# Hybrid attention, RWKV and gated linear-recurrence mixer followed by a mixture-of-experts layer

A Trainium2 kernel in Tile, and a series of changes to it. Each change is traced through the code, then its result is given.

The kernel normalises and modulates x, then runs three mixer branches over 256 tokens of width 1024: an RWKV recurrence in two halves of four 128-row groups, stick-breaking attention over eight heads, and a gated linear recurrence in four pairs. Dense projections load weight columns into `raw`, split weights and activations into F32R high and low parts, and accumulate 24 matmuls in one PSUM tile of tag mm. The branches are gated and summed into acc, projected by w_out and added to x, after which 32 experts each gather up to 64 tokens by one-hot matmuls, with a conditional loop for experts that hold more. SBUF is carved into pools that open and close by phase, on a left and a right side. The scheduler derives all semaphores from the recorded accesses to each tile, and the slots of each tag bound how far loads run ahead.

## The inputs

The reference program's inputs, by name, type and shape:

~~~text
x: float32 [1, 256, 1024]
c: float32 [1, 1024]
w_ada: float32 [1, 1024, 6144]
b_ada: float32 [1, 6144]
norm_mix: float32 [1, 1024]
norm_moe: float32 [1, 1024]
norm_final: float32 [1024]
w_in: float32 [1, 1024, 11520]
conv_w: float32 [1, 4, 1024]
conv_b: float32 [1, 1024]
lru_wa: float32 [1, 16, 64, 64]
lru_ba: float32 [1, 1024]
lru_wx: float32 [1, 16, 64, 64]
lru_bx: float32 [1, 1024]
lru_lambda: float32 [1, 1024]
rw_mu: float32 [1, 3328]
rw_w0: float32 [1, 1024]
rw_w_up: float32 [1, 64, 1024]
rw_a0: float32 [1, 1024]
rw_a_up: float32 [1, 64, 1024]
rw_g_up: float32 [1, 128, 1024]
rw_k_k: float32 [1, 1024]
rw_k_a: float32 [1, 1024]
rw_r_k: float32 [1, 16, 64]
rw_lnx_w: float32 [1, 1024]
rw_lnx_b: float32 [1, 1024]
p_lru: float32 [1, 1024, 1024]
p_sb: float32 [1, 1024, 1024]
p_rwkv: float32 [1, 1024, 1024]
w_out: float32 [1, 1024, 1024]
w_router: float32 [1, 1024, 32]
b_router: float32 [1, 32]
w_gu: float32 [1, 32, 1024, 2048]
b_gu: float32 [1, 32, 2048]
w_down: float32 [1, 32, 1024, 1024]
b_down: float32 [1, 32, 1024]
~~~

## The kernel

This version passes the check below.

~~~python
import math
import numpy as np
import concourse.bass as bass
import concourse.bacc as _bacc
import concourse.tile as _tile
from concourse import mybir
from concourse.bass_utils import run_bass_kernel_spmd
F32 = mybir.dt.float32
F32R = mybir.dt.float32r
I32 = mybir.dt.int32
AF = mybir.ActivationFunctionType
ALU = mybir.AluOpType
AX = mybir.AxisListType
PS = bass.MemoryType.PSUM
DR = bass.MemoryType.DRAM
D = 1024
S = 256
KT = 8
NE = 32
TOPK = 4
SLOTS = 64
EPS = 1e-6
GN_EPS = 1e-5 * 64
KAPPA = math.exp(-0.5)
BIG = 3.0e38
OFF_LX, OFF_LG, OFF_Q, OFF_K, OFF_V = 0, 1024, 2048, 3072, 4096
OFF_RW = 5120
OFF_LORA = OFF_RW + 3072
OFF_GATE = OFF_RW + 3328
PACK = [("c", 8), ("b_ada", 48), ("norm_mix", 8), ("norm_moe", 8), ("conv_w", 32), ("conv_b", 8),
        ("lru_ba", 8), ("lru_bx", 8), ("lru_lambda", 8), ("rw_mu", 26), ("rw_w0", 8), ("rw_a0", 8),
        ("rw_k_k", 8), ("rw_k_a", 8), ("rw_r_k", 8), ("rw_lnx_w", 8), ("rw_lnx_b", 8)]
PCOL = {}
_n = 0
for _name, _w in PACK:
    PCOL[_name] = _n
    _n += _w
NPC = _n
def r32(ap):
    return ap.bitcast(F32)
def bcast(ap, pos, n):
    b = ap.unsqueeze(pos)
    shape = list(b.shape)
    shape[pos] = n
    return b.to_broadcast(shape)
class Pools:
    def __init__(self, tc):
        self.tc, self.open = tc, []
    def __call__(self, name, **kw):
        p = self.tc.alloc_tile_pool(name=name, **kw)
        self.open.append(p)
        return p
    def close(self, *pools):
        for p in pools:
            self.open.remove(p)
            p.release()
def body(tc, I, out, dbg=None, stop=None):
    pools = Pools(tc)
    trace(tc, pools, I, out, dbg, stop)
    pools.close(*reversed(pools.open))
def trace(tc, pools, I, out, dbg, stop):
    nc = tc.nc
    T, V, A, G, SY = nc.tensor, nc.vector, nc.scalar, nc.gpsimd, nc.sync
    dbg = dbg or {}
    def dump(name, ap):
        if name in dbg:
            SY.dma_start(dbg[name], ap)
    const = pools("const", bufs=1)
    psum = pools("psum", bufs=1, space=PS)
    dram = pools("dram", bufs=2, space=DR)
    mixer = pools("mixer", bufs=1)
    wpool = pools("wpool", bufs=1)
    start = pools("start", bufs=1, side="right")
    def ytile(name, dt=F32, tag=None):
        return mixer.tile([128, KT, S], dt, name=name, tag=tag or name, bufs=1)
    def ring_of(pool, tag, shape, bufs):
        def make(name, dt=F32):
            return pool.tile(list(shape), dt, name=name, tag=tag, bufs=bufs)
        return make
    pc = const.tile([128, NPC], F32, name="pc")
    SY.dma_start(pc, I["pc"])
    xn = start.tile([128, 2, D], F32, name="xn")
    SY.dma_start(xn, I["x"].rearrange("(a p) d -> p a d", p=128))
    def P(name, j=0, n=1):
        return pc[:, PCOL[name] + j:PCOL[name] + j + n]
    ident = const.tile([128, 128], F32, name="ident")
    onesq = const.tile([128, 128], F32, name="onesq")
    G.memset(onesq, 1.0)
    G.affine_select(ident, onesq, [[-1, 128]], ALU.is_equal, 0.0, base=0, channel_multiplier=1)
    epst = const.tile([128, 2], F32, name="epst")
    G.memset(epst[:, 0:1], EPS)
    G.memset(epst[:, 1:2], GN_EPS)
    NSP = 4
    def ada_src(col):
        return I["w_ada"].rearrange("(k p) n -> p k n", p=128)[:, :, col:col + 256]
    def load(src, col):
        t = wpool.tile([128, KT, 256], F32, name="raw", tag="raw", bufs=2)
        SY.dma_start(t, src.rearrange("(k p) n -> p k n", p=128)[:, :, col:col + 256])
        return t
    nsplit = [0]
    def split_w(raw, c, pool=None):
        src = raw[:, :, c * 128:c * 128 + 128]
        hi = wpool.tile([128, KT, 128], F32R, name="whi", tag="whi", bufs=NSP)
        lo = wpool.tile([128, KT, 128], F32R, name="wlo", tag="wlo", bufs=NSP)
        A.activation(hi, src, AF.Copy)
        nsplit[0] += 1
        eng = G if (nsplit[0] % 3 == 0 if pool is None else pool) else V
        eng.tensor_tensor(lo, src, r32(hi), ALU.subtract)
        return hi, lo
    def split_x(src, hi, lo):
        A.activation(hi, src, AF.Copy)
        V.tensor_tensor(lo, src, r32(hi), ALU.subtract)
    def mm3(ps, w, x, xs=slice(0, S), swap=False):
        n = 0
        for k in range(KT):
            for i, j in ((0, 0), (0, 1), (1, 0)):
                a, b = w[i][:, k], x[j][:, k, xs]
                if swap:
                    a, b = b, a
                T.matmul(ps, a, b, start=(n == 0), stop=(n == 3 * KT - 1))
                n += 1
    def pmm(name="mm"):
        return psum.tile([128, 512], F32, name=name, tag="mm", bufs=2)
    def proj(w, x):
        ps = pmm()[:, 0:S]
        mm3(ps, w, x)
        return ps
    def ptp(shape, name="tp"):
        return psum.tile(shape, F32, name=name, tag="tp", bufs=3)
    def pch(shape, name="ch"):
        return psum.tile(shape, F32, name=name, tag="ch", bufs=3)
    csil = const.tile([128, 8], F32, name="csil")
    A.activation(csil, P("c", 0, 8), AF.Sigmoid)
    V.tensor_tensor(csil, csil, P("c", 0, 8), ALU.mult)
    crep = const.tile([128, 8, 32], F32, name="crep")
    V.tensor_copy(crep, bcast(csil, 2, 32))
    quad = const.tile([128, 128], F32, name="quad")
    V.tensor_reduce(quad[:, 0:1], ident[:, 0:128:32], AX.X, ALU.add)
    V.tensor_copy(quad[:, 1:128], quad[:, 0:1].to_broadcast([128, 127]))
    def ada_part(raw):
        ps = ptp([128, 256], "adaps")
        for kk in range(0, KT, 4):
            for j in range(4):
                T.matmul(ps[32 * j:32 * j + 32], crep[:, kk + j, :], raw[:, kk + j], start=(kk == 0), stop=(kk == 4))
        r = const.tile([128, 256], F32, name="adarow", tag="adarow", bufs=2)
        V.tensor_copy(r, ps)
        return r
    def ada_cols(raw, col, dst):
        r = ada_part(raw)
        ps = ptp([128, 2], "adacol")
        for i in range(2):
            T.matmul(ps[:, i:i + 1], r[:, i * 128:i * 128 + 128], quad[:, 0:1], start=True, stop=True)
        V.tensor_tensor(dst, ps, P("b_ada", col // 128, 2), ALU.add)
    def row_bcast(cols, dst, pool, name):
        for q in range(2):
            ps = pch([128, 512], "rowbc")
            for i in range(4):
                dg = pool.tile([128, 128], F32, name=name, bufs=2)
                V.tensor_scalar(dg, ident, cols[:, q * 4 + i:q * 4 + i + 1], None, ALU.mult)
                T.matmul(ps[:, i * 128:i * 128 + 128], onesq, dg, start=True, stop=True)
            A.activation(dst[:, q * 512:q * 512 + 512], ps, AF.Copy)
    def rstd_of(src, n, name, pool):
        ss = const.tile([128, 2], F32, name=name)
        for t in range(2):
            junk = pool.tile([128, D], F32, name="sqjunk", tag="sqjunk", bufs=1)
            A.activation(junk, src[:, t], AF.Square, accum_out=ss[:, t:t + 1])
        A.activation(ss, ss, AF.Sqrt, bias=epst[:, 0:1], scale=1.0 / n)
        V.reciprocal(ss, ss)
        return ss
    adam = const.tile([128, 16], F32, name="adam")
    adaf = const.tile([128, 16], F32, name="adaf")
    adag = const.tile([128, 16], F32, name="adag")
    rs1 = rstd_of(xn, D, "rs1", start)
    for t in range(2):
        V.tensor_scalar(xn[:, t], xn[:, t], rs1[:, t:t + 1], None, ALU.mult)
    xnT = start.tile([128, KT, S], F32, name="xnT")
    for k in range(0, KT, 2):
        tp = ptp([128, 2, 2, 128])
        for kk in range(2):
            for t in range(2):
                T.transpose(tp[:, kk, t], xn[:, t, (k + kk) * 128:(k + kk + 1) * 128], ident)
        A.activation(xnT[:, k:k + 2].rearrange("p k s -> p (k s)"), tp.rearrange("p k t s -> p (k t s)"), AF.Copy)
    for i in range(8):
        raw = start.tile([128, KT, 256], F32, name="raw0", tag="raw0", bufs=6)
        SY.dma_start(raw, ada_src(i * 256))
        ada_cols(raw, i * 256, adam[:, 2 * i:2 * i + 2])
    A1 = const.tile([128, 8], F32, name="A1")
    V.scalar_tensor_tensor(A1, adam[:, 8:16], 1.0, P("norm_mix", 0, 8), ALU.add, ALU.mult)
    hhi = mixer.tile([128, KT, S], F32R, name="hhi")
    hlo = mixer.tile([128, KT, S], F32R, name="hlo")
    for k in range(KT):
        h32 = start.tile([128, S], F32, name="h32", tag="h32", bufs=3)
        V.tensor_scalar(h32, xnT[:, k], A1[:, k:k + 1], adam[:, k:k + 1], ALU.mult, ALU.add)
        A.activation(hhi[:, k], h32, AF.Copy)
        V.tensor_tensor(hlo[:, k], h32, r32(hhi[:, k]), ALU.subtract)
    dump("hT", r32(hhi))
    dump("hTl", r32(hlo))
    if stop == "h":
        return
    pools.close(start)
    rw = pools("rw", bufs=1, side="right")
    upw = mixer.tile([128, D], F32, name="upw")
    SY.dma_start(upw[0:64], I["rw_w_up"])
    SY.dma_start(upw[64:128], I["rw_a_up"])
    gup = mixer.tile([128, D], F32, name="gup")
    SY.dma_start(gup, I["rw_g_up"])
    gmask = mixer.tile([128, 128], F32, name="gmask")
    for hb in range(2):
        sl = slice(hb * 64, hb * 64 + 64)
        G.affine_select(gmask[sl, 0:64], onesq[sl, 0:64], [[1, 64]], ALU.is_gt, 0.0,
                        base=0, channel_multiplier=-1)
        G.affine_select(gmask[sl, 64:128], onesq[sl, 0:64], [[1, 64]], ALU.is_ge, 0.0,
                        base=0, channel_multiplier=-1)
    bones = mixer.tile([128, 128], F32, name="bones")
    G.memset(bones, 0.0)
    G.memset(bones[0:64, 0:64], 1.0)
    G.memset(bones[64:128, 64:128], 1.0)
    hsum = mixer.tile([128, 4, 8], F32, name="hsum")
    G.memset(hsum, 0.0)
    for c in range(4):
        for h in range(2):
            G.memset(hsum[h * 64:h * 64 + 64, c, 2 * c + h:2 * c + h + 1], 1.0)
    hexp = mixer.tile([8, 4, 128], F32, name="hexp")
    for c in range(4):
        tp = ptp([8, 128])
        T.transpose(tp, hsum[:, c, :], ident)
        V.tensor_copy(hexp[:, c, :], tp)
    smask = mixer.tile([128, 4, 64], F32, name="smask")
    G.memset(smask, 1.0)
    G.memset(smask[:, :, 0:1], 0.0)
    omu = mixer.tile([128, 26], F32, name="omu")
    V.tensor_scalar(omu, P("rw_mu", 0, 26), -1.0, 1.0, ALU.mult, ALU.add)
    oka = mixer.tile([128, 8], F32, name="oka")
    V.tensor_scalar(oka, P("rw_k_a", 0, 8), -1.0, 1.0, ALU.mult, ALU.add)
    w_in = I["w_in"]
    h2 = (hhi, hlo)
    def ch(ap):
        return ap.rearrange("p (c t) -> p c t", c=4)
    def mixed(ps, j, dst):
        A.activation(dst, ps, AF.Copy, scale=omu[:, j:j + 1])
        V.scalar_tensor_tensor(dst[:, 1:S], ps[:, 0:S - 1], P("rw_mu", j), dst[:, 1:S], ALU.mult, ALU.add)
    lora = mixer.tile([128, S], F32, name="lora")
    sgx = mixer.tile([128, S], F32, name="sgx")
    raw = load(w_in, OFF_LORA)
    mixed(proj(split_w(raw, 0), h2), 24, lora)
    A.activation(lora[0:64], lora[0:64], AF.Tanh)
    mixed(proj(split_w(raw, 1), h2), 25, sgx)
    A.activation(sgx, sgx, AF.Sigmoid)
    yc = ytile("yc")
    i1 = ring_of(rw, "i1", (128, S), 8)
    def rwkv_half(b):
        qr = rw.tile([128, 4, 4, 128], F32, name="qr")
        bk = rw.tile([128, 4, 4, 128], F32, name="bk")
        sav = rw.tile([128, 4, 4, 128], F32, name="sav")
        cs = rw.tile([128, 4, S], F32, name="cs", tag="r4")
        bv = rw.tile([128, 4, S], F32, name="bv")
        ssq = pch([8, S], "ssq")
        for pr in range(2):
            col = OFF_RW + b * 512 + pr * 256
            cls = [pr * 2, pr * 2 + 1]
            raw = load(w_in, col)
            for cc, cl in enumerate(cls):
                ct = b * 4 + cl
                ups = ptp([128, S])
                T.matmul(ups, upw[0:64, ct * 128:ct * 128 + 128], lora[0:64], start=True, stop=True)
                sg = i1("sg")
                A.activation(sg, ups, AF.Sigmoid, bias=P("rw_w0", ct))
                V.tensor_tensor_scan(cs[:, cl], smask.rearrange("p c t -> p (c t)"), sg, 0.0, ALU.mult, ALU.add)
                aps = ptp([128, S])
                T.matmul(aps, upw[64:128, ct * 128:ct * 128 + 128], lora[64:128], start=True, stop=True)
                A.activation(bk[:, cl, :, 0:64], ch(aps), AF.Sigmoid, bias=P("rw_a0", ct))
                rv = qr[:, cl, :, 64:128]
                psr = pmm()
                V.memset(psr[:, 1:2], 0.0)
                mm3(psr[:, 2:S + 2], split_w(raw, cc), h2)
                A.activation(rv, ch(psr[:, 2:S + 2]), AF.Copy, scale=omu[:, ct:ct + 1])
                V.scalar_tensor_tensor(rv, ch(psr[:, 1:S + 1]), P("rw_mu", ct), rv, ALU.mult, ALU.add)
            raw = load(w_in, col + 1024)
            for cc, cl in enumerate(cls):
                ct = b * 4 + cl
                kx = i1("kx")
                mixed(proj(split_w(raw, cc), h2), 8 + ct, kx)
                k_sq = i1("k_sq")
                A.activation(k_sq, kx, AF.Square, scale=P("rw_k_k", ct))
                T.matmul(ssq, hsum[:, cl, :], k_sq, start=(cl == 0), stop=(cl == 3))
                V.tensor_scalar(qr[:, cl, :, 0:64], ch(kx), P("rw_k_k", ct), None, ALU.mult)
                ka = i1("ka")
                V.tensor_scalar(ch(ka), bk[:, cl, :, 0:64], P("rw_k_a", ct), oka[:, ct:ct + 1], ALU.mult, ALU.add)
                V.tensor_tensor(bk[:, cl, :, 64:128], ch(ka), ch(kx), ALU.mult)
            raw = load(w_in, col + 2048)
            for cc, cl in enumerate(cls):
                ct = b * 4 + cl
                vv = i1("vv")
                mixed(proj(split_w(raw, cc), h2), 16 + ct, vv)
                tp = ptp([128, 2, 128])
                for t in range(2):
                    T.transpose(tp[:, t], vv[:, t * 128:t * 128 + 128], ident)
                V.tensor_copy(sav[64:128, cl, 0:4:2], tp[0:64])
                A.activation(sav[64:128, cl, 1:4:2], tp[64:128], AF.Copy)
                bo = i1("bo")
                V.scalar_tensor_tensor(ch(bo), qr[:, cl, :, 64:128], P("rw_r_k", ct), bk[:, cl, :, 64:128],
                                       ALU.mult, ALU.mult)
                bps = ptp([128, S])
                T.matmul(bps, bones, bo, start=True, stop=True)
                V.tensor_tensor(bv[:, cl], bps, vv, ALU.mult)
        nrm = rw.tile([8, S], F32, name="nrm")
        A.activation(nrm, ssq, AF.Sqrt)
        V.tensor_scalar(nrm, nrm, 1e-12, None, ALU.max)
        V.reciprocal(nrm, nrm)
        pe = rw.tile([128, 4, 4, 65], F32, name="pe", tag="pe", bufs=1)
        G.memset(pe[:, :, :, 0:1], 1.0)
        A.activation(pe[:, :, :, 1:65], cs.rearrange("p k (c t) -> p k c t", c=4), AF.Exp, scale=-KAPPA)
        A.activation(cs, cs, AF.Exp, scale=KAPPA)
        pend = rw.tile([128, 4, 4], F32, name="pend", tag="pend", bufs=2)
        G.tensor_copy(pend, pe[:, :, :, 64])
        for cl in range(4):
            nps = pch([128, S])
            T.matmul(nps, hexp[:, cl, :], nrm, start=True, stop=True)
            q = qr[:, cl, :, 0:64]
            V.tensor_tensor(q, q, ch(nps), ALU.mult)
            bb = bk[:, cl, :, 0:64]
            V.tensor_tensor(bb, bb, q, ALU.mult)
            V.tensor_tensor(q, q, pe[:, cl, :, 0:64], ALU.mult)
            rv = qr[:, cl, :, 64:128]
            V.tensor_tensor(rv, rv, pe[:, cl, :, 1:65], ALU.mult)
            b4 = bk[:, cl].rearrange("p c (u t) -> p c u t", u=2)
            V.tensor_tensor(b4, b4, bcast(ch(cs[:, cl]), 2, 2), ALU.mult)
        if b == 0:
            dump('qr', qr)
            dump('bk', bk)
        gm = rw.tile([128, 4, 2, 4, 128], F32, name="gm", tag="gm", bufs=1)
        for cl in range(4):
            pss = [pch([128, 4, 128], "gps") for _ in range(2)]
            for c in range(4):
                for h in range(2):
                    sl = slice(h * 64, h * 64 + 64)
                    T.matmul(pss[h][:, c], bk[sl, cl, c], qr[sl, cl, c], start=True, stop=True)
            for h in range(2):
                V.tensor_tensor(gm[:, cl, h], pss[h], bcast(gmask, 1, 4), ALU.mult)
            tp = pch([128, 4, 128])
            for c in range(4):
                T.transpose(tp[:, c], bk[:, cl, c], ident)
            A.activation(bk[:, cl], tp, AF.Copy)
        gl = gm.rearrange("p a b c t -> p (a b c) t")
        ldr = dram.tile([2, 32, 32, 32], F32, name="ldr")
        for d in range(2):
            sl = slice(d * 32, d * 32 + 32)
            G.dma_start(ldr[d].rearrange("n j t -> j n t"), gl[sl, :, d * 32:d * 32 + 32])
        lb = sav[0:64, 0:2].rearrange("p a c i -> p (a c i)").rearrange("p (j t) -> p j t", j=32)
        G.dma_start(lb, ldr.rearrange("d n j t -> (d n) j t"))
        xb = sav[0:64, 2:4].rearrange("p a c i -> p (a c i)").rearrange("p (j t) -> p j t", j=32)
        G.memset(xb, 0.0)
        G.memset(xb.rearrange("p a b -> p (a b)")[:, 0:1024:33], 1.0)
        for j in range(31):
            n, m = 31 - j, j + 1
            t3 = rw.tile([128, S], F32, name="subt", tag="subt", bufs=2)[0:64, 0:n * m].rearrange("p (a b) -> p a b", a=n)
            V.tensor_tensor(t3, bcast(lb[:, j, j + 1:32], 2, m), bcast(xb[:, j, 0:m], 1, n), ALU.mult)
            V.tensor_tensor(xb[:, j + 1:32, 0:m], xb[:, j + 1:32, 0:m], t3, ALU.subtract)
        xbt = lb
        A.activation(xbt, xb.rearrange("p t m -> p m t"), AF.Copy)
        xdr = dram.tile([32, 32, 32], F32, name="xdr")
        xtdr = dram.tile([2, 32, 32, 32], F32, name="xtdr")
        G.dma_start(xdr, xb[0:32])
        G.dma_start(xtdr.rearrange("d n m t -> (d n) m t"), xbt)
        au = rw.tile([128, 32, 32], F32, name="au", tag="r4")
        arm, ub = au[0:32], au[32:64]
        G.dma_start(arm, xdr.rearrange("n t m -> t n m"))
        for d in range(2):
            sl = slice(d * 32, d * 32 + 32)
            G.dma_start(gl[sl, :, d * 32:d * 32 + 32], xtdr[d].rearrange("n m t -> m n t"))
        for q in range(2):
            ps = pch([128, 16, 32])
            for n in range(16):
                T.matmul(ps[32:64, n], gl[0:32, q * 16 + n, 32:64], arm[:, q * 16 + n], start=True, stop=True,
                         tile_position=(0, 32))
            A.activation(ub[:, q * 16:q * 16 + 16], ps[32:64], AF.Copy)
        for q in range(2):
            ps = pch([128, 16, 32])
            for n in range(16):
                T.matmul(ps[0:32, n], ub[:, q * 16 + n], gl[32:64, q * 16 + n, 32:64], start=True, stop=True,
                         tile_position=(32, 0))
            V.tensor_scalar(gl[0:32, q * 16:q * 16 + 16, 32:64], ps[0:32], -1.0, None, ALU.mult)
        if b == 0:
            dump('gm', gm)
            dump('xb', xb)
        yt = rw.tile([128, 2, 512], F32, name="yt")
        st = rw.tile([128, 4, 128], F32, name="st", tag="st", bufs=1)
        G.memset(st, 0.0)
        for c in range(4):
            z = pch([128, 4, 2, 64], "z")
            for p in range(4):
                if c:
                    T.matmul(z[:, p].rearrange("p h i -> p (h i)"), qr[:, p, c], st[:, p], start=(p == 0), stop=False,
                             skip_group_check=True)
                for h in range(2):
                    T.matmul(z[:, p, h], gm[64:128, p, h, c], sav[64:128, p, c, h * 64:h * 64 + 64],
                             start=(c + p + h == 0), stop=False, skip_group_check=True)
            rhs = rw.tile([64, 4, 2, 64], F32, name="rhs", tag="rhs", bufs=1)
            A.activation(rhs, z[0:64], AF.Copy, scale=-1.0)
            sps = pch([64, 4, 2, 64], "sps")
            for p in range(4):
                for h in range(2):
                    T.matmul(sps[:, p, h], gm[0:64, p, h, c, 0:64], rhs[:, p, h], start=True, stop=True)
            V.tensor_copy(sav[0:64, :, c], sps.rearrange("p a h i -> p a (h i)"))
            for p in range(4):
                for h in range(2):
                    T.matmul(z[64:128, p, h], gm[0:64, p, h, c, 64:128], sav[0:64, p, c, h * 64:h * 64 + 64],
                             start=False, stop=True, skip_group_check=True, tile_position=(0, 64))
            if c < 3:
                nps = pch([128, 4, 128], "nps")
                for p in range(4):
                    T.matmul(nps[:, p], bk[:, p, c], sav[:, p, c], start=True, stop=True)
                for h in range(2):
                    sl = slice(h * 64, h * 64 + 64)
                    pcb = bcast(pend[sl, :, c], 2, 64)
                    if c:
                        V.tensor_tensor(st[sl, :, sl], nps[sl, :, sl], st[sl, :, sl], ALU.add)
                        V.tensor_tensor(st[sl, :, sl], st[sl, :, sl], pcb, ALU.mult)
                    else:
                        V.tensor_tensor(st[sl, :, sl], nps[sl, :, sl], pcb, ALU.mult)
            A.activation(yt[(c % 2) * 64:(c % 2) * 64 + 64, c // 2], z[64:128].rearrange("p a h i -> p (a h i)"),
                         AF.Copy)
        if b == 0:
            dump('yt', yt)
            dump('sav', sav)
        yv = yt.rearrange("p a (h i) -> p a h i", i=64)
        mean = rw.tile([128, 2, 8], F32, name="mean", tag="mean", bufs=2)
        V.tensor_reduce(mean, yv, AX.X, ALU.add)
        V.tensor_scalar(mean, mean, 1.0 / 64, None, ALU.mult)
        sq = rw.tile([128, 2, 8, 64], F32, name="sq", tag="r4")
        for t in range(2):
            V.tensor_tensor(yv[:, t], yv[:, t], bcast(mean[:, t], 2, 64), ALU.subtract)
            A.activation(sq[:, t], yv[:, t], AF.Square)
        var = rw.tile([128, 2, 8], F32, name="var", tag="mean", bufs=2)
        V.tensor_reduce(var, sq, AX.X, ALU.add)
        A.activation(var, var, AF.Sqrt, bias=epst[:, 1:2], scale=1.0 / 64)
        V.reciprocal(var, var)
        for t in range(2):
            V.tensor_tensor(yv[:, t], yv[:, t], bcast(var[:, t], 2, 64), ALU.mult)
        for cl in range(4):
            ct = b * 4 + cl
            tp = pch([128, 2, 128])
            for t in range(2):
                T.transpose(tp[:, t], yt[:, t, cl * 128:cl * 128 + 128], ident)
            y = rw.tile([128, S], F32, name="yc32", tag="subt", bufs=2)
            V.tensor_scalar(y, tp.rearrange("p a t -> p (a t)"), P("rw_lnx_w", ct), P("rw_lnx_b", ct),
                            ALU.mult, ALU.add)
            V.tensor_tensor(y, y, bv[:, cl], ALU.add)
            gps = pch([128, S])
            T.matmul(gps, gup[:, ct * 128:ct * 128 + 128], sgx, start=True, stop=True)
            V.tensor_tensor(yc[:, ct], y, gps, ALU.mult)
    lam = P("lru_lambda", 0, 8)
    spt = const.tile([128, 5, 8], F32, name="spt")
    y_, s_, q_, sp8, nsp8 = (spt[:, i] for i in range(5))
    V.scalar_tensor_tensor(y_, lam, -1.0, lam, ALU.mult, ALU.max)
    A.activation(y_, y_, AF.Exp, scale=-1.0)
    V.tensor_scalar(s_, y_, 2.0, None, ALU.add)
    V.reciprocal(s_, s_)
    V.tensor_tensor(s_, s_, y_, ALU.mult)
    V.tensor_tensor(q_, s_, s_, ALU.mult)
    V.tensor_scalar(sp8, q_, 1.0 / 21, 1.0 / 19, ALU.mult, ALU.add)
    for i in range(17, 0, -2):
        V.tensor_tensor(sp8, sp8, q_, ALU.mult)
        V.tensor_scalar(sp8, sp8, 1.0 / i, None, ALU.add)
    V.tensor_tensor(sp8, sp8, s_, ALU.mult)
    V.tensor_scalar(y_, lam, -1.0, 0.0, ALU.mult, ALU.max)
    V.scalar_tensor_tensor(sp8, sp8, 2.0, y_, ALU.mult, ALU.add)
    V.tensor_scalar(sp8, sp8, 8.0, None, ALU.mult)
    V.tensor_scalar(nsp8, sp8, -1.0, None, ALU.mult)
    rwkv_half(0)
    later = list(range(12))
    def ada_next():
        if not later:
            return
        i = later.pop(0)
        raw = load(I["w_ada"], 2048 + i * 256)
        ada_cols(raw, 2048 + i * 256, adag[:, 2 * i:2 * i + 2] if i < 4 else adaf[:, 2 * i - 8:2 * i - 6])
    ap = pools("attn", bufs=1)
    a1 = ring_of(ap, "a1", (128, S), 10)
    ybhl = ytile("ybhi", F32R, "h0"), ytile("yblo", F32R, "l0")
    def attention(hd, qs, ks, vc):
        vt = a1("vt").rearrange("p (a t) -> p a t", a=2)
        tp = ptp([128, 2, 128])
        for t in range(2):
            T.transpose(tp[:, t], vc[:, t * 128:t * 128 + 128], ident)
        V.tensor_copy(vt, tp)
        z = ptp([128, 3, 128], "z")
        T.matmul(z[:, 0], qs[:, 0:128], ks[:, 0:128], start=True, stop=True)
        T.matmul(z[:, 1:3].rearrange("p b k -> p (b k)"), qs[:, 128:256], ks, start=True, stop=True)
        def w3(name, n=384):
            return ap.tile([128, n], F32, name=name, tag=name, bufs=1)
        stay, beta = w3("stay"), w3("beta")
        blk = lambda ap: ap.rearrange("p (b k) -> p b k", b=3)
        A.activation(blk(stay), z, AF.Sigmoid, scale=-1.0)
        A.activation(blk(beta), z, AF.Sigmoid)
        for t, fill in ((stay, 1.0), (beta, 0.0)):
            d = blk(t)[:, 0:3:2]
            G.affine_select(d, d, [[0, 2], [-1, 128]], ALU.is_gt, fill, base=0, channel_multiplier=1)
        ex = w3("ex", 386)
        G.memset(ex[:, 128:129], 1.0)
        G.memset(ex[:, 385:386], 1.0)
        for lo, n, eo in ((0, 128, 0), (128, 256, 129)):
            V.tensor_tensor_scan(ex[:, eo:eo + n][:, ::-1], stay[:, lo:lo + n][:, ::-1], onesq[:, 0:1].to_broadcast([128, n]), 1.0,
                                 ALU.mult, ALU.mult)
            V.tensor_tensor(beta[:, lo:lo + n], beta[:, lo:lo + n], ex[:, eo + 1:eo + 1 + n], ALU.mult)
        tp = ptp([128, 3, 128])
        for i in range(3):
            T.transpose(tp[:, i], blk(beta)[:, i], ident)
        at = w3("at")
        A.activation(blk(at), tp, AF.Copy)
        yp = ptp([128, S])
        T.matmul(yp, vt[:, 0], at[:, 0:256], start=True, stop=False)
        T.matmul(yp[:, 128:256], vt[:, 1], at[:, 256:384], start=False, stop=True)
        split_x(yp, ybhl[0][:, hd], ybhl[1][:, hd])
    def attention_pair(pr):
        qkv = []
        for i, o in enumerate((OFF_Q, OFF_K, OFF_V)):
            raw = load(w_in, o + pr * 256)
            ada_next()
            for cc in range(2):
                t = a1("qkv")
                ps = proj(split_w(raw, cc), h2)
                if i == 0:
                    A.activation(t, ps, AF.Copy, scale=128.0 ** -0.5)
                else:
                    V.tensor_copy(t, ps)
                qkv.append(t)
        for cc in range(2):
            attention(pr * 2 + cc, *qkv[cc::2])
    for pr in range(4):
        attention_pair(pr)
    pools.close(ap)
    rwkv_half(1)
    lp = pools("lru", bufs=1)
    l1 = ring_of(lp, "l1", (128, S), 5)
    l2 = ring_of(lp, "l2", (128, 2, S), 6)
    ya = ytile("ya")
    lruw = lp.tile([128, 2, 2, 128], F32, name="lruw")
    G.memset(lruw, 0.0)
    def lru_pair(b):
        s8 = l2("s8")
        ix = l2("ix")
        gt = l2("gt")
        raw_x, raw_g = load(w_in, OFF_LX + b * 256), load(w_in, OFF_LG + b * 256)
        if True:
            for cl in range(2):
                cc = cl
                ct = b * 2 + cl
                gw = lruw[:, ct % 2]
                for h in range(2):
                    hs_ = slice(h * 64, h * 64 + 64)
                    SY.dma_start(gw[hs_, :, hs_], I["lru_w"][2 * ct + h])
                ps = proj(split_w(raw_x, cc, True), h2)
                xr = lp.tile([128, 3 + S], F32, name="xr", tag="xr", bufs=1)
                G.memset(xr[:, 0:3], 0.0)
                A.activation(xr[:, 3:3 + S], ps, AF.Copy)
                xc = l1("xc")
                A.activation(xc, ps, AF.Identity, scale=P("conv_w", ct), bias=P("conv_b", ct))
                for kk in range(1, 4):
                    V.scalar_tensor_tensor(xc, xr[:, 3 - kk:3 - kk + S], P("conv_w", kk * 8 + ct), xc,
                                           ALU.mult, ALU.add)
                rps, ips = ptp([128, S]), ptp([128, S])
                T.matmul(rps, gw[:, 0], xc, start=True, stop=True)
                T.matmul(ips, gw[:, 1], xc, start=True, stop=True)
                si = l1("si")
                A.activation(s8[:, cl], rps, AF.Sigmoid, bias=P("lru_ba", ct))
                A.activation(si, ips, AF.Sigmoid, bias=P("lru_bx", ct))
                V.tensor_tensor(ix[:, cl], si, xc, ALU.mult)
                ps = proj(split_w(raw_g, cc, True), h2)
                gr, gq = l1("gr"), l1("gq")
                A.activation(gr, ps, AF.Copy)
                A.activation(gq, ps, AF.Square, scale=math.sqrt(0.044715))
                V.scalar_tensor_tensor(gq, gq, 1.0, gr, ALU.add, ALU.mult)
                A.activation(gq, gq, AF.Tanh, scale=math.sqrt(2.0 / math.pi))
                V.scalar_tensor_tensor(gt[:, cl], gq, 1.0, gr, ALU.add, ALU.mult)
        aa, bb = l2("aa"), l2("bb")
        for cl in range(2):
            A.activation(aa[:, cl], s8[:, cl], AF.Exp, scale=nsp8[:, b * 2 + cl:b * 2 + cl + 1])
        for cl in range(2):
            A.activation(s8[:, cl], s8[:, cl], AF.Tanh, scale=sp8[:, b * 2 + cl:b * 2 + cl + 1])
        A.activation(bb, aa, AF.Square)
        V.scalar_tensor_tensor(bb.rearrange("p c t -> p (c t)"), bb.rearrange("p c t -> p (c t)"), 1.0,
                               s8.rearrange("p c t -> p (c t)"), ALU.add, ALU.mult)
        A.activation(bb, bb, AF.Sqrt)
        V.tensor_tensor(bb, bb, ix, ALU.mult)
        for cl in range(2):
            hs = l1("hs")
            V.tensor_tensor_scan(hs, aa[:, cl], bb[:, cl], 0.0, ALU.mult, ALU.add)
            V.scalar_tensor_tensor(ya[:, b * 2 + cl], hs, 0.5, gt[:, cl], ALU.mult, ALU.mult)
    for pr in range(4):
        lru_pair(pr)
    pools.close(lp)
    dump("ya", ya)
    dump("yc", yc)
    mg = pools("merge", bufs=1)
    g1 = ring_of(mg, "g1", (128, S), 2)
    yahl = tuple(mg.tile([128, KT, S], F32R, name="ya" + t, tag=t, bufs=1) for t in ("h1", "l1"))
    for k in range(KT):
        split_x(ya[:, k], yahl[0][:, k], yahl[1][:, k])
    acc = ytile("acc", tag="ya")
    mhl = None
    for br, (yhl, pw) in enumerate(((ybhl, "p_sb"), (yahl, "p_lru"), (None, "p_rwkv"))):
        gcol = OFF_GATE + (1024, 0, 2048)[br]
        if br == 2:
            yhl = ytile("ychi", F32R, "h0"), ytile("yclo", F32R, "l0")
            for k in range(KT):
                split_x(yc[:, k], yhl[0][:, k], yhl[1][:, k])
            mhl = tuple(mg.tile([128, KT, S], F32R, name="m" + t, tag=t, bufs=1) for t in ("h1", "l1"))
        for pr in range(4):
            raw_g, raw_p = load(w_in, gcol + pr * 256), load(I[pw], pr * 256)
            for cc in range(2):
                ct = pr * 2 + cc
                sg = g1("gsig")
                A.activation(sg, proj(split_w(raw_g, cc), h2), AF.Sigmoid)
                ps = proj(split_w(raw_p, cc), yhl)
                if br == 0:
                    V.tensor_tensor(acc[:, ct], ps, sg, ALU.mult)
                else:
                    V.tensor_tensor(sg, ps, sg, ALU.mult)
                    V.tensor_tensor(acc[:, ct], acc[:, ct], sg, ALU.add)
                if br == 2:
                    split_x(acc[:, ct], mhl[0][:, ct], mhl[1][:, ct])
    pools.close(rw)
    keep = pools("keep", bufs=1, side="right")
    ring = pools("ring", bufs=1, side="right")
    tail = pools("tail", bufs=1)
    gmix = tail.tile([128, D], F32, name="gmix")
    row_bcast(adag[:, 0:8], gmix, tail, "gdiag")
    x1 = keep.tile([128, 2, D], F32, name="x1")
    SY.dma_start(x1, I["x"].rearrange("(a p) d -> p a d", p=128))
    for pr in range(4):
        raw = load(I["w_out"], pr * 256)
        ps = [pmm()[:, 0:256] for _ in range(2)]
        for q in range(2):
            hi = wpool.tile([128, 4, 256], F32R, name="wohi", tag="whi", bufs=NSP)
            lo = wpool.tile([128, 4, 256], F32R, name="wolo", tag="wlo", bufs=NSP)
            split_x(raw[:, q * 4:q * 4 + 4], hi, lo)
            for t in range(2):
                for k in range(4):
                    for i, (w, x) in enumerate(((hi, 0), (hi, 1), (lo, 0))):
                        T.matmul(ps[t], mhl[x][:, q * 4 + k, t * 128:t * 128 + 128], w[:, k],
                                 start=(q + k + i == 0), stop=(q * 4 + k == 7 and i == 2))
        csl = slice(pr * 256, pr * 256 + 256)
        for t in range(2):
            t_ = tail.tile([128, 256], F32, name="gm_t", tag="gm_t", bufs=4)
            V.tensor_tensor(t_, ps[t], gmix[:, csl], ALU.mult)
            V.tensor_tensor(x1[:, t, csl], x1[:, t, csl], t_, ALU.add)
    dump("x1", x1)
    pools.close(tail, mg, wpool, mixer)
    ring2 = pools("ring2", bufs=1)
    if stop == "x1":
        return
    moe = pools("moe", bufs=1)
    def mt(name, shape, bufs=1, tag=None):
        return moe.tile(list(shape), F32, name=name, tag=tag or name, bufs=bufs)
    wr = mt("wr", [128, KT, NE])
    G.dma_start(wr, I["w_router"].rearrange("(k p) e -> p k e", p=128))
    brb = mt("brb", [128, NE])
    G.dma_start(brb, I["b_router"][0].partition_broadcast(128))
    bgu = mt("bgu", [128, 2 * D])
    G.memset(bgu, 0.0)
    G.dma_start(bgu[0:NE], I["b_gu"])
    bdn = mt("bdn", [NE, D])
    G.dma_start(bdn, I["b_down"])
    gfin = mt("gfin", [128, D])
    G.dma_start(gfin, I["norm_final"][0].partition_broadcast(128))
    iot_i = moe.tile([128, 2, SLOTS], I32, name="iot_i")
    G.iota(iot_i, [[0, 2], [1, SLOTS]], base=0, channel_multiplier=0)
    iot = mt("iot", [128, 2 * SLOTS])
    V.tensor_copy(iot, iot_i.rearrange("p a b -> p (a b)"))
    before = mt("before", [128, 128])
    G.affine_select(before, onesq, [[1, 128]], ALU.is_gt, 0.0, base=0, channel_multiplier=-1)
    rs2 = rstd_of(x1, D, "rs2", moe)
    xn2 = mt("xn2", [128, 2, D])
    for t in range(2):
        V.tensor_scalar(xn2[:, t], x1[:, t], rs2[:, t:t + 1], None, ALU.mult)
    A2 = const.tile([128, 8], F32, name="A2")
    V.scalar_tensor_tensor(A2, adaf[:, 8:16], 1.0, P("norm_moe", 0, 8), ALU.add, ALU.mult)
    sh2 = adaf[:, 0:8]
    h2T = mt("h2T", [128, KT, S], tag="h2y")
    for k in range(0, KT, 2):
        tp = ptp([128, 2, 2, 128])
        for kk in range(2):
            for t in range(2):
                T.transpose(tp[:, kk, t], xn2[:, t, (k + kk) * 128:(k + kk + 1) * 128], ident)
            V.tensor_scalar(h2T[:, k + kk], tp[:, kk].rearrange("p t s -> p (t s)"), A2[:, k + kk:k + kk + 1],
                            sh2[:, k + kk:k + kk + 1], ALU.mult, ALU.add)
    lg, sel, wd, rk = (mt(n, [128, 2, NE]) for n in ("lg", "sel", "wd", "rk"))
    for t in range(2):
        ps = ptp([128, NE])
        for k in range(KT):
            T.matmul(ps, h2T[:, k, t * 128:t * 128 + 128], wr[:, k], start=(k == 0), stop=(k == KT - 1))
        V.tensor_tensor(lg[:, t], ps, brb, ALU.add)
        m8, sm = mt("m8", [128, 8], 2), mt("sm", [128, 8], 2)
        V.max(m8, lg[:, t])
        V.tensor_scalar(sm[:, 0:1], m8[:, 0:1], -1.0, None, ALU.mult)
        A.activation(wd[:, t], lg[:, t], AF.Exp, bias=sm[:, 0:1])
        A.activation(sm[:, 4:8], m8[:, 0:4], AF.Exp, bias=sm[:, 0:1], accum_out=sm[:, 1:2])
        V.reciprocal(sm[:, 1:2], sm[:, 1:2])
        V.memset(m8[:, 4:8], BIG)
        V.match_replace(sel[:, t], m8, lg[:, t], -BIG)
        V.tensor_tensor(sel[:, t], sel[:, t], lg[:, t], ALU.not_equal)
        V.scalar_tensor_tensor(wd[:, t], wd[:, t], sm[:, 1:2], sel[:, t], ALU.mult, ALU.mult)
    for t in range(2):
        ps = ptp([128, NE])
        T.matmul(ps, before, sel[:, t], start=True, stop=(t == 0))
        if t:
            T.matmul(ps, onesq, sel[:, 0], start=False, stop=True)
        V.scalar_tensor_tensor(rk[:, t], ps, 1.0, sel[:, t], ALU.add, ALU.mult)
        V.tensor_scalar(rk[:, t], rk[:, t], -1.0, None, ALU.add)
    dump("lg", lg)
    cps = ptp([128, NE], "cnt_ps")
    for t in range(2):
        T.matmul(cps[0:1], onesq[:, 0:1], sel[:, t], start=(t == 0), stop=(t == 1))
    cnt = mt("cnt", [1, 1])
    V.tensor_reduce(cnt, cps[0:1], AX.X, ALU.max)
    cnt_i = moe.tile([1, 1], I32, name="cnt_i")
    V.tensor_copy(cnt_i, cnt)
    y = mt("y", [128, 2, D], tag="h2y")
    wdT = mt("wdT", [NE, S])
    tp = ptp([128, 2, 128])
    for t in range(2):
        T.transpose(tp[0:NE, t], wd[:, t], ident)
    V.tensor_copy(wdT, tp[0:NE].rearrange("p a t -> p (a t)"))
    for t in range(2):
        for hf in range(2):
            ps = pch([128, 512], "y0")
            T.matmul(ps, wdT[:, t * 128:t * 128 + 128], bdn[:, hf * 512:hf * 512 + 512], start=True, stop=True)
            A.activation(y[:, t, hf * 512:hf * 512 + 512], ps, AF.Copy)
    NA, NB = 7, 8
    nload = [0]
    def ew(src):
        n = nload[0] % (NA + NB)
        nload[0] += 1
        if n < NA:
            t = ring.tile([128, 2 * D], F32, name="ew", tag="ew", bufs=NA)
        else:
            t = ring2.tile([128, 2 * D], F32, name="ew", tag="ew", bufs=NB)
        SY.dma_start(t.rearrange("p (k n) -> p k n", k=src.shape[1]), src)
        return t
    gffn = mt("gffn", [128, D])
    def expert(gu, dn, onehot, bgu, rk_, wd_):
        sm_ = mt("s_g", [128, 2, SLOTS], 2)
        sw = mt("s_w", [128, 2, 2 * SLOTS], 2)
        for t in range(2):
            V.tensor_scalar(sm_[:, t], iot[:, 0:SLOTS], rk_[t], None, ALU.is_equal)
            V.tensor_scalar(sw[:, t], iot, rk_[t], wd_[t], ALU.is_equal, ALU.mult)
        xps = ptp([128, KT, SLOTS], "xps")
        for k in range(KT):
            for t in range(2):
                T.matmul(xps[:, k], xn2[:, t, k * 128:k * 128 + 128], sm_[:, t], start=(t == 0), stop=(t == 1))
        xe = mt("xe", [128, KT, SLOTS], 2)
        V.tensor_tensor(xe, xps, bcast(A2, 2, SLOTS), ALU.mult)
        V.tensor_tensor(xe, xe, bcast(sh2, 2, SLOTS), ALU.add)
        tp = ptp([128, 2, 128], "swt_ps")
        for t in range(2):
            T.transpose(tp[:, t], sw[:, t], ident)
        swt = mt("swt", [128, 2, 128], 2)
        A.activation(swt, tp, AF.Copy)
        pg, pu = (psum.tile([128, 512], F32, name=n, tag="mm", bufs=2) for n in ("pg", "pu"))
        for j, p in enumerate((pg, pu)):
            for hf in range(2):
                c0 = j * D + hf * 512
                T.matmul(p[hf * 64:hf * 64 + 64], onehot, bgu[:, c0:c0 + 512], start=True, stop=False)
        for k in range(KT):
            w = gu[k]
            for j, p in enumerate((pg, pu)):
                for hf in range(2):
                    c0 = j * D + hf * 512
                    T.matmul(p[hf * 64:hf * 64 + 64], xe[:, k], w[:, c0:c0 + 512], start=False, stop=(k == KT - 1))
        g_, s_, u_ = mt("g_", [128, 512]), mt("s_", [128, 512]), mt("u_", [128, 512], 2)
        V.tensor_scalar(g_, pg, 7.0, None, ALU.min)
        A.activation(s_, g_, AF.Sigmoid, scale=1.702)
        V.tensor_scalar(u_, pu, 7.0, -7.0, ALU.min, ALU.max)
        V.scalar_tensor_tensor(u_, u_, 1.0, g_, ALU.add, ALU.mult)
        V.tensor_tensor(u_, u_, s_, ALU.mult)
        tp = ptp([128, 4, 128], "act_ps")
        for i in range(4):
            T.transpose(tp[:, i], u_[:, i * 128:i * 128 + 128], ident)
        at = mt("act", [128, 4, 128], 2)
        A.activation(at, tp, AF.Copy)
        pd = pch([128, 512], "pd")
        for k in range(KT):
            w = dn[k // 2][:, k % 2 * D:k % 2 * D + D]
            for hf in range(2):
                T.matmul(pd[hf * 64:hf * 64 + 64], at[:, k % 4, (k // 4) * 64:(k // 4) * 64 + 64],
                         w[:, hf * 512:hf * 512 + 512], start=(k == 0), stop=(k == KT - 1))
        yd = mt("yd", [128, 512], 2)
        A.activation(yd, pd, AF.Copy)
        for t in range(2):
            for hf in range(2):
                ps = pch([128, 512], "pc")
                sl = slice(hf * 64, hf * 64 + 64)
                T.matmul(ps, swt[sl, t], yd[sl], start=True, stop=True)
                d = y[:, t, hf * 512:hf * 512 + 512]
                V.tensor_tensor(d, d, ps, ALU.add)
    gsrc = I["w_gu"].rearrange("e (q k p) n -> e q p k n", p=128, k=1)
    dsrc = I["w_down"].rearrange("e (q k p) n -> e q p k n", p=128, k=2)
    for e in range(NE):
        gu = [ew(gsrc[e, q]) for q in range(8)]
        dn = [ew(dsrc[e, q]) for q in range(4)]
        expert(gu, dn, ident[:, e:e + 1].to_broadcast([128, SLOTS]), bgu, [rk[:, t, e:e + 1] for t in range(2)],
               [wd[:, t, e:e + 1] for t in range(2)])
        if e == 1:
            for i in range(4):
                raw = ew(ada_src(5120 + i * 256))
                ada_cols(raw.rearrange("p (k n) -> p k n", k=KT), 5120 + i * 256, adag[:, 8 + 2 * i:10 + 2 * i])
            row_bcast(adag[:, 8:16], gffn, moe, "gdiag")
    most = nc.values_load(cnt_i, min_val=0, max_val=S)
    with tc.If(most > SLOTS):
        idr = dram.tile([NE, NE], F32, name="idr")
        SY.dma_start(idr, ident[0:NE, 0:NE])
        with tc.For_i(0, NE) as e:
            pick = mt("pick", [128, NE])
            SY.dma_start(pick, idr[bass.ds(e, 1)][0].partition_broadcast(128))
            SY.dma_start(bgu[0:1], I["b_gu"][bass.ds(e, 1)])
            rke, wde, pr_ = mt("rke", [128, 2]), mt("wde", [128, 2]), mt("pr_", [128, 2, NE])
            for src, dst in ((rk, rke), (wd, wde)):
                V.tensor_tensor(pr_, src, bcast(pick, 1, 2), ALU.mult)
                V.tensor_reduce(dst, pr_, AX.X, ALU.add)
            gu = [ew(gsrc[bass.ds(e, 1), q][0]) for q in range(8)]
            dn = [ew(dsrc[bass.ds(e, 1), q][0]) for q in range(4)]
            for b in range(1, S // SLOTS):
                V.tensor_scalar(rke, rke, -float(SLOTS), None, ALU.add)
                expert(gu, dn, ident[:, 0:1].to_broadcast([128, SLOTS]), bgu, [rke[:, t:t + 1] for t in range(2)],
                       [wde[:, t:t + 1] for t in range(2)])
    for t in range(2):
        V.tensor_tensor(y[:, t], y[:, t], gffn, ALU.mult)
        V.tensor_tensor(y[:, t], y[:, t], x1[:, t], ALU.add)
    rs3 = rstd_of(y, D, "rs3", moe)
    for t in range(2):
        V.scalar_tensor_tensor(y[:, t], y[:, t], rs3[:, t:t + 1], gfin, ALU.mult, ALU.mult)
        SY.dma_start(out.rearrange("b (a p) d -> p (b a) d", p=128)[:, t], y[:, t])
def layout(x, c, w_ada, b_ada, norm_mix, norm_moe, norm_final, w_in, conv_w, conv_b,
           lru_wa, lru_ba, lru_wx, lru_bx, lru_lambda, rw_mu, rw_w0, rw_w_up, rw_a0, rw_a_up,
           rw_g_up, rw_k_k, rw_k_a, rw_r_k, rw_lnx_w, rw_lnx_b, p_lru, p_sb, p_rwkv, w_out,
           w_router, b_router, w_gu, b_gu, w_down, b_down):
    a = {k: np.asarray(v) for k, v in locals().items()}
    pc = np.concatenate([a[n].reshape(-1, 128).T for n, _ in PACK], axis=1)
    res = {"x": a["x"][0], "pc": np.ascontiguousarray(pc), "norm_final": a["norm_final"].reshape(1, -1), "b_router": a["b_router"]}
    for n in ("w_ada", "w_in", "rw_w_up", "rw_a_up", "rw_g_up", "p_lru", "p_sb", "p_rwkv",
              "w_out", "w_router", "w_gu", "b_gu", "w_down", "b_down"):
        res[n] = a[n][0]
    res["lru_w"] = np.stack([a["lru_wa"][0], a["lru_wx"][0]], axis=2)
    return res
def kernel(**inputs):
    arrays = layout(**inputs)
    nc = _bacc.Bacc("TRN2", target_bir_lowering=False, num_devices=1)
    I = {n: nc.dram_tensor(f"in_{n}_dram", v.shape, mybir.dt.from_np(v.dtype), kind="ExternalInput").ap()
         for n, v in arrays.items()}
    out = nc.dram_tensor("out_0_dram", (1, S, D), F32, kind="ExternalOutput").ap()
    with _tile.TileContext(nc) as tc:
        body(tc, I, out)
    r = run_bass_kernel_spmd(nc, [{f"in_{n}_dram": v for n, v in arrays.items()}], core_ids=[0])
    return r.results[0]["out_0_dram"]
~~~

## The check

Each version is built for the chip and then run in the instruction-level simulator with its race detector on. The run must end, and the outputs must be finite and agree with the reference within bounds. A version can fail by a data race (a PSUM bank conflict among them), a semaphore race, a deadlock, NaN or inf, wrong values, a read of memory that it has not written, or a refusal by the build. The simulator fills memory that was never written with NaN and refuses most reads of bytes that still belong to an earlier tile. Tile gives a tile its slot at its first write; tiles of one tag take their slots in the order in which the code first writes them, while other ready work may be reordered; a deadlock over slots is found when the kernel is built.

## Change 1, to the kernel above

~~~diff
--- before.py
+++ after.py
@@ -555,30 +555,30 @@
                 G.memset(xr[:, 0:3], 0.0)
                 A.activation(xr[:, 3:3 + S], ps, AF.Copy)
                 xc = l1("xc")
-                A.activation(xc, ps, AF.Identity, scale=P("conv_w", ct), bias=P("conv_b", ct))
+                V.tensor_scalar(xc, xr[:, 3:3 + S], P("conv_w", ct), P("conv_b", ct), ALU.mult, ALU.add)
                 for kk in range(1, 4):
                     V.scalar_tensor_tensor(xc, xr[:, 3 - kk:3 - kk + S], P("conv_w", kk * 8 + ct), xc,
                                            ALU.mult, ALU.add)
                 rps, ips = ptp([128, S]), ptp([128, S])
                 T.matmul(rps, gw[:, 0], xc, start=True, stop=True)
                 T.matmul(ips, gw[:, 1], xc, start=True, stop=True)
-                si = l1("si")
-                A.activation(s8[:, cl], rps, AF.Sigmoid, bias=P("lru_ba", ct))
+                sr, si = l1("sr"), l1("si")
+                A.activation(sr, rps, AF.Sigmoid, bias=P("lru_ba", ct))
+                V.tensor_scalar(s8[:, cl], sr, sp8[:, ct:ct + 1], None, ALU.mult)
                 A.activation(si, ips, AF.Sigmoid, bias=P("lru_bx", ct))
                 V.tensor_tensor(ix[:, cl], si, xc, ALU.mult)
-                ps = proj(split_w(raw_g, cc, True), h2)
+                ps = proj(split_w(raw_g, cc), h2)
                 gr, gq = l1("gr"), l1("gq")
                 A.activation(gr, ps, AF.Copy)
-                A.activation(gq, ps, AF.Square, scale=math.sqrt(0.044715))
-                V.scalar_tensor_tensor(gq, gq, 1.0, gr, ALU.add, ALU.mult)
+                A.activation(gq, ps, AF.Square)
+                V.tensor_scalar(gq, gq, 0.044715, 1.0, ALU.mult, ALU.add)
+                V.tensor_tensor(gq, gq, gr, ALU.mult)
                 A.activation(gq, gq, AF.Tanh, scale=math.sqrt(2.0 / math.pi))
                 V.scalar_tensor_tensor(gt[:, cl], gq, 1.0, gr, ALU.add, ALU.mult)
         aa, bb = l2("aa"), l2("bb")
-        for cl in range(2):
-            A.activation(aa[:, cl], s8[:, cl], AF.Exp, scale=nsp8[:, b * 2 + cl:b * 2 + cl + 1])
-        for cl in range(2):
-            A.activation(s8[:, cl], s8[:, cl], AF.Tanh, scale=sp8[:, b * 2 + cl:b * 2 + cl + 1])
-        A.activation(bb, aa, AF.Square)
+        A.activation(aa, s8, AF.Exp, scale=-1.0)
+        A.activation(s8, s8, AF.Tanh)
+        V.tensor_tensor(bb, aa, aa, ALU.mult)
         V.scalar_tensor_tensor(bb.rearrange("p c t -> p (c t)"), bb.rearrange("p c t -> p (c t)"), 1.0,
                                s8.rearrange("p c t -> p (c t)"), ALU.add, ALU.mult)
         A.activation(bb, bb, AF.Sqrt)
~~~

The convolution's first tap, the GELU polynomial's coefficient and the square of aa move from activations to vector instructions, one split_w drops its engine choice, and the sigmoid goes through a new tile sr and is multiplied by sp8 into s8. Two things are to be checked: whether the five l1 slots serve the tiles now drawn from them, and whether sp8 enters the Exp and Tanh arguments exactly once.

`l1 = ring_of(lp, "l1", (128, S), 5)` now serves xc, sr, si, gr and gq, first written in that order in each `cl` body, and two hs tiles per pair. xc and si are last read by `V.tensor_tensor(ix[:, cl], si, xc, ALU.mult)`, sr by the multiply into s8, gr and gq by the line that writes `gt[:, cl]`, and each hs by the line after its scan. When any of these tiles is first written, every reader of the tile five places before it stands earlier in the code and needs nothing later. The five slots therefore form no circle.

s8 holds sr times `sp8[:, ct:ct + 1]`. `A.activation(aa, s8, AF.Exp, scale=-1.0)` yields exp(-sp8·sr), which nsp8, sp8 times -1, also gave. Tanh has no scale, so sp8 enters each argument once. Exp reads s8 before Tanh overwrites it, a tracked write-after-read on one engine. With bb as aa·aa, (bb + 1)·tanh is still 1 - aa².

The first tap reads columns 3 onward of xr, the copy of ps, and gq is still (0.044715·x² + 1)·x.

Verdict: it passes the check.

Result: the version passed the check.

## Change 2, to the kernel above

This one passes the check and is taken as given; a later change starts from it.

~~~diff
--- before.py
+++ after.py
@@ -474,7 +474,7 @@
             return
         i = later.pop(0)
         raw = load(I["w_ada"], 2048 + i * 256)
-        ada_cols(raw, 2048 + i * 256, adag[:, 2 * i:2 * i + 2] if i < 4 else adaf[:, 2 * i - 8:2 * i - 6])
+        ada_cols(r32(raw), 2048 + i * 256, adag[:, 2 * i:2 * i + 2] if i < 4 else adaf[:, 2 * i - 8:2 * i - 6])
     ap = pools("attn", bufs=1)
     a1 = ring_of(ap, "a1", (128, S), 10)
     ybhl = ytile("ybhi", F32R, "h0"), ytile("yblo", F32R, "l0")
~~~

## Change 3, on top of change 2

~~~diff
--- before.py
+++ after.py
@@ -68,8 +68,9 @@
     const = pools("const", bufs=1)
     psum = pools("psum", bufs=1, space=PS)
     dram = pools("dram", bufs=2, space=DR)
+    fin = pools("fin", bufs=1)
+    wpool = pools("wpool", bufs=1)
     mixer = pools("mixer", bufs=1)
-    wpool = pools("wpool", bufs=1)
     start = pools("start", bufs=1, side="right")
     def ytile(name, dt=F32, tag=None):
         return mixer.tile([128, KT, S], dt, name=name, tag=tag or name, bufs=1)
@@ -90,22 +91,21 @@
     epst = const.tile([128, 2], F32, name="epst")
     G.memset(epst[:, 0:1], EPS)
     G.memset(epst[:, 1:2], GN_EPS)
-    NSP = 4
+    NRAW, NSP = 4, 4
     def ada_src(col):
         return I["w_ada"].rearrange("(k p) n -> p k n", p=128)[:, :, col:col + 256]
     def load(src, col):
-        t = wpool.tile([128, KT, 256], F32, name="raw", tag="raw", bufs=2)
-        SY.dma_start(t, src.rearrange("(k p) n -> p k n", p=128)[:, :, col:col + 256])
+        t = wpool.tile([128, KT, 256], F32R, name="raw", tag="raw", bufs=NRAW)
+        SY.dma_start(r32(t), src.rearrange("(k p) n -> p k n", p=128)[:, :, col:col + 256])
         return t
     nsplit = [0]
     def split_w(raw, c, pool=None):
-        src = raw[:, :, c * 128:c * 128 + 128]
+        lo = raw[:, :, c * 128:c * 128 + 128]
         hi = wpool.tile([128, KT, 128], F32R, name="whi", tag="whi", bufs=NSP)
-        lo = wpool.tile([128, KT, 128], F32R, name="wlo", tag="wlo", bufs=NSP)
-        A.activation(hi, src, AF.Copy)
+        A.activation(hi, r32(lo), AF.Copy)
         nsplit[0] += 1
         eng = G if (nsplit[0] % 3 == 0 if pool is None else pool) else V
-        eng.tensor_tensor(lo, src, r32(hi), ALU.subtract)
+        eng.tensor_tensor(lo, r32(lo), r32(hi), ALU.subtract)
         return hi, lo
     def split_x(src, hi, lo):
         A.activation(hi, src, AF.Copy)
~~~

An empty pool fin is added, wpool is allocated before mixer, and raw becomes a four-slot F32R tile in which split_w writes lo in place of a wlo tile. Two things are to be checked: whether pools.close(tail, mg, wpool, mixer) releases the pools in an order their new allocation allows, and whether split_x on w_out still reads full F32 values from raw.

The left side now opens const, fin, wpool and mixer, and later mg and tail. `pools.close(tail, mg, wpool, mixer)` drops wpool before mixer, although mixer now opens after wpool on the same side, and ring2 opens after both are dropped. The w_out tile is filled through `r32(t)` and no split_w writes into it, so all 32 bits of each value are there for split_x. The sizes decide first.

Per partition, wpool holds raw at 4 × 8 KiB, whi at 4 × 4 KiB, and still wlo at 4 × 4 KiB, because the w_out loop keeps `tag="wlo", bufs=NSP`: 64 KiB. mixer has six `[128, KT, S]` slots, 48 KiB, and 14.3 KiB of smaller tiles. rw takes 71.3 KiB and const 5.9 KiB. Together that is 203.5 KiB, all open at `ap = pools("attn", bufs=1)`.

attn asks for ten 1 KiB a1 slots and the four tiles stay, beta, ex and at of 1.5 KiB each, 16 KiB. The Trainium skill's page "SBUF — State Buffer" gives ≈208 KiB usable, so under 5 KiB remain and attn has no room.

Verdict: the build refuses it.

Result: the version was refused by the build.

~~~text
ValueError: Not enough space for pool "attn" with 16.03125 kb per partition, max_allocated=0 in MemoryType.SB. There was 4.3125 kb per partition left
  Pool allocated at kernel.py:50
  line 853, in kernel: body(tc, I, out)
  line 60, in body: pools.close(*reversed(pools.open))
  line 56, in close: p.release()
~~~

## Change 4, on top of change 1

~~~diff
--- before.py
+++ after.py
@@ -550,7 +550,7 @@
                 for h in range(2):
                     hs_ = slice(h * 64, h * 64 + 64)
                     SY.dma_start(gw[hs_, :, hs_], I["lru_w"][2 * ct + h])
-                ps = proj(split_w(raw_x, cc, True), h2)
+                ps = proj(split_w(raw_x, cc), h2)
                 xr = lp.tile([128, 3 + S], F32, name="xr", tag="xr", bufs=1)
                 G.memset(xr[:, 0:3], 0.0)
                 A.activation(xr[:, 3:3 + S], ps, AF.Copy)
@@ -576,9 +576,11 @@
                 A.activation(gq, gq, AF.Tanh, scale=math.sqrt(2.0 / math.pi))
                 V.scalar_tensor_tensor(gt[:, cl], gq, 1.0, gr, ALU.add, ALU.mult)
         aa, bb = l2("aa"), l2("bb")
-        A.activation(aa, s8, AF.Exp, scale=-1.0)
-        A.activation(s8, s8, AF.Tanh)
-        V.tensor_tensor(bb, aa, aa, ALU.mult)
+        for cl in range(2):
+            A.activation(aa[:, cl], s8[:, cl], AF.Exp, scale=nsp8[:, b * 2 + cl:b * 2 + cl + 1])
+        for cl in range(2):
+            A.activation(s8[:, cl], s8[:, cl], AF.Tanh, scale=sp8[:, b * 2 + cl:b * 2 + cl + 1])
+        A.activation(bb, aa, AF.Square)
         V.scalar_tensor_tensor(bb.rearrange("p c t -> p (c t)"), bb.rearrange("p c t -> p (c t)"), 1.0,
                                s8.rearrange("p c t -> p (c t)"), ALU.add, ALU.mult)
         A.activation(bb, bb, AF.Sqrt)
~~~

The split of raw_x takes split_w's default engine choice, aa and s8 are computed per cl with nsp8 and sp8 as activation scales, and bb comes from a Square activation. Two things are to be checked: whether s8 holds the bare sigmoid when those scales are applied, and whether all reads of s8 by Exp precede its overwrite by Tanh.

In the version it starts from, the sigmoid lands in sr and `V.tensor_scalar(s8[:, cl], sr, sp8[:, ct:ct + 1], None, ALU.mult)` writes s8, a line that the diff leaves in place. s8 is therefore sp8·sr when the new loops run. With ct equal to `b * 2 + cl`, `scale=nsp8[:, b * 2 + cl:b * 2 + cl + 1]` multiplies the same channel's factor in again: aa becomes exp(-sp8²·sr), and Tanh takes sp8²·sr.

sp8 is eight times softplus(-lambda). For lambda 0 that is 5.55, and with sr at 0.5 the decay should be exp(-2.77), 0.063; the new lines give exp(-15.4), 2e-7. A positive sp8 equals its own square only at 1, so the other channels come out wrong. bb follows the same wrong argument, since (aa² + 1)·tanh is 1 - aa².

At the second place both Exp activations come before either Tanh, and the overwrite of s8 is a tracked write-after-read, so the order holds. The engine chosen for raw_x changes no value. The scan nevertheless runs with wrong aa and bb, and ya carries them through `p_lru` into the output.

Verdict: it gives wrong values.

Result: the version gave wrong values.

~~~text
output 0 (1, 256, 1024): relative error 1.738e-01 (under 2e-2 is asked for); farthest at (0, 172, 728): -55.70102310180664 for 41.754573822021484
~~~

## Change 5, to the kernel above

~~~diff
--- before.py
+++ after.py
@@ -632,8 +632,8 @@
         raw = load(I["w_out"], pr * 256)
         ps = [pmm()[:, 0:256] for _ in range(2)]
         for q in range(2):
-            hi = wpool.tile([128, 4, 256], F32R, name="wohi", tag="whi", bufs=NSP)
-            lo = wpool.tile([128, 4, 256], F32R, name="wolo", tag="wlo", bufs=NSP)
+            hi = wpool.tile([128, 4, 256], F32R, name="wohi", tag="whi", bufs=3)
+            lo = wpool.tile([128, 4, 256], F32R, name="wolo", tag="wlo", bufs=3)
             split_x(raw[:, q * 4:q * 4 + 4], hi, lo)
             for t in range(2):
                 for k in range(4):
@@ -646,7 +646,7 @@
             V.tensor_tensor(t_, ps[t], gmix[:, csl], ALU.mult)
             V.tensor_tensor(x1[:, t, csl], x1[:, t, csl], t_, ALU.add)
     dump("x1", x1)
-    pools.close(tail, mg, wpool, mixer)
+    pools.close(tail, wpool, mixer)
     ring2 = pools("ring2", bufs=1)
     if stop == "x1":
         return
@@ -677,7 +677,7 @@
     A2 = const.tile([128, 8], F32, name="A2")
     V.scalar_tensor_tensor(A2, adaf[:, 8:16], 1.0, P("norm_moe", 0, 8), ALU.add, ALU.mult)
     sh2 = adaf[:, 0:8]
-    h2T = mt("h2T", [128, KT, S], tag="h2y")
+    h2T = mt("h2T", [128, KT, S])
     for k in range(0, KT, 2):
         tp = ptp([128, 2, 2, 128])
         for kk in range(2):
~~~

The w_out loop requests its whi and wlo tiles with three buffers, mg is dropped from the pools.close call before ring2, and h2T gets its own tag instead of h2y. Two things are to be checked: whether tags whi and wlo may be requested with bufs=3 after split_w used NSP, and whether wpool and mixer can be released while mg stays open.

`NSP` is 4, and split_w requests `tag="whi", bufs=NSP` and `tag="wlo", bufs=NSP` from wpool. Its first call is in `mixed(proj(split_w(raw, 0), h2), 24, lora)`, long before w_out, and wpool stays open until after the w_out loop. That loop asks the same pool for `name="wohi", tag="whi", bufs=3`. Tiles of one tag share one set of bufs slots, so whi would have to be four slots and three at once. The shapes agree at 4 KiB per partition; the counts do not. The request for hi at pr 0, q 0 is the first to contradict, ahead of the one for lo.

At the second place mg, opened after mixer and wpool, keeps two 8 KiB tiles and two 1 KiB gsig slots, 18 KiB. h2T without tag h2y adds 8 KiB to moe, making 79 KiB. With const at 6, keep at 8, ring at 56 and ring2 at 64, the sum is 231 KiB against the ≈208 KiB of the Trainium skill's SBUF page. The release of wpool and mixer beneath the open mg, and the opening of moe, both come after the loop, so the whi request stops the build first.

Verdict: the build refuses it.

Result: the version was refused by the build.

~~~text
AssertionError: In a pool, same tags must have the same bufs, align_bytes and offset, but bufs 3 != 4 or align_bytes 32 != 32 or offset None != None for whi
  line 853, in kernel: body(tc, I, out)
  line 59, in body: trace(tc, pools, I, out, dbg, stop)
  line 635, in trace: hi = wpool.tile([128, 4, 256], F32R, name="wohi", tag="whi", bufs=3)
~~~
